# A change to a kernel

A Trainium2 kernel in raw Bass. Each change is traced through the code before it is run; then its result is given, and at the end why.

## The inputs

From the reference program:

~~~python
D_MODEL = 2048
BATCH = 1
SEQ = 256
DEPTH = 1
DILATED_GROUPS = ((128, 1), (512, 4), (2048, 16))
N_ATTN_GROUPS = len(DILATED_GROUPS)
HEADS_PER_GROUP = 4
HEAD_DIM = 128
N_ATTN_HEADS = N_ATTN_GROUPS * HEADS_PER_GROUP
QKV_W = N_ATTN_HEADS * HEAD_DIM
ATTN_OUT = HEADS_PER_GROUP * HEAD_DIM
REL_BUCKETS = 32
REL_MAX_DIST = 2048
D_INNER = 2 * D_MODEL
SSM_HEAD_DIM = 64
SSM_HEADS = D_INNER // SSM_HEAD_DIM
SSM_GROUPS = 8
HEADS_PER_SSM_GROUP = SSM_HEADS // SSM_GROUPS
D_STATE = 128
CONV_K = 4
CHUNK = 128
CONV_DIM = D_INNER + 2 * SSM_GROUPS * D_STATE
D_FF = ((8 * D_MODEL // 3 + 255) // 256) * 256
SPLITS = (QKV_W, QKV_W, QKV_W, D_INNER, CONV_DIM, SSM_HEADS, D_MODEL, D_MODEL)
N_IN = sum(SPLITS)
EPS = 1e-6
BRANCH_WIDTH = D_MODEL // 2
N_BRANCH = 3
PLE_DIM = 256
NORM_EPS = 1e-6
LRU_BLOCK = 64
LRU_BLOCKS = BRANCH_WIDTH // LRU_BLOCK
CONV_WIDTH = 4
LRU_C = 8.0
NSA_HEADS = BRANCH_WIDTH // HEAD_DIM
NSA_KV_HEADS = 2
CMP_BLOCK = 32
CMP_STRIDE = 16
def setup_inputs(seed=0):
    out = dict(first_inputs(seed))
    for name, value in second_inputs(seed + 1).items():
        if name != "x":
            out[name + "_2"] = value
    return out
def setup_inputs(seed=0):
    import zlib
    import numpy as np
    out = dict(_drawn_inputs(seed))
    spreads = {}
    factors = {'b_mod': 3.621,
     'conv_b': 8.0,
     'd_skip': 4.404,
     'ssm_norm_w': 3.161,
     'conv_b_2': 2.744,
     'lru_ba_2': 52.161,
     'lru_bx_2': 22.084,
     'cmp_pos_2': 8.0,
     'nsa_q_gain_2': 8.0,
     'nsa_k_gain_2': 8.0,
     'fox_q_gain_2': 8.0,
     'fox_k_gain_2': 8.0}
    for name, (base, spread) in spreads.items():
        noise = np.random.default_rng([zlib.crc32(name.encode()), seed]).standard_normal(out[name].shape)
        drawn = base * np.exp(spread * noise) if base else spread * noise
        out[name] = jnp.asarray(drawn.astype(out[name].dtype))
    for name, factor in factors.items():
        out[name] = (out[name] * factor).astype(out[name].dtype)
    return out
~~~

## The kernel

This version passes the check below. Parts that the changes do not touch are left out, as marked.

~~~python
from contextlib import ExitStack
import numpy as np
import concourse.bass as bass
from concourse import mybir
F32 = mybir.dt.float32
F32R = mybir.dt.float32r
ALU = mybir.AluOpType
ACT = mybir.ActivationFunctionType
AX = mybir.AxisListType
P = 128
S = 256
D = 2048
# ... lines 13 to 36 left out
CST = [
    ("c", 16), ("bmod", 96), ("n1", 16), ("n2", 16), ("fin", 16), ("cw", 48 * 4), ("cb", 48),
    ("dtb", 1), ("alog", 1), ("dsk", 32), ("ssmn", 32), ("rel", 12),
# ... lines 40 to 55 left out
def first_and_second_block(nc, w16, w11, wm, cst_d, onehot, xt, pt, wab, cw2, out):
    ctx = ExitStack()
    with ctx:
        BASE = 16512
        CSTB = BASE + 98304
        W = CSTB + 9216
        def sb(name, shape, offset, dt=F32):
            return nc.alloc_sbuf_tensor_at(name, shape, dt, offset=offset)
        def sem(name):
            return ctx.enter_context(nc.semaphore(name))
        raw = sb("raw", [P, 4, 16, P], BASE)
        wlo = sb("wlo", [P, 4, 16, P], BASE, F32R)
        whi = sb("whi", [P, 4, 16, P], BASE + 32768, F32R)
        act2 = sb("act2", [P, DT, 2, S], BASE + 65536, F32R)
# ... lines 70 to 75 left out
        decn = sb("decn", [P, 64], CSTB + 7296)
        gain1 = sb("gain1", [P, DT], CSTB + 7552)
        gain2 = sb("gain2", [P, DT], CSTB + 7616)
        mx = sb("mx", [P, 2, 4], CSTB + 7680)
        nmx = sb("nmx", [P, 2, 4], CSTB + 7712)
        sums = sb("sums", [P, 2, 4], CSTB + 7744)
        rsum = sb("rsum", [P, 2, 4], CSTB + 7776)
        cact = sb("cact", [P, 16], CSTB + 7808)
        aneg = sb("aneg", [P, 1], CSTB + 7872)
        nudge = sb("nudge", [P, 8], CSTB + 7904)
        spl = sb("spl", [P, 8], CSTB + 7936)
        rstd = sb("rstd", [P, S], CSTB + 8192)
        def C(name, a=0, n=1):
            return cst[:, CO[name] + a:CO[name] + a + n]
        def Cd(name, a):
            return cst[:, CO[name] + a:CO[name] + a + 1]
        ident = C("ident", 0, 128)
        xT = sb("xT", [P, DT, S], W)
        sqT = sb("sqT", [P, 4, S], W + 16384)
        mraw_a = sb("mraw_a", [P, 4, 4, 512], W + 36864)
        mraw_b = sb("mraw_b", [P, 4, 4, 512], W + 57344)
        mraw_w = sb("mraw_w", [P, 2, 4, 512], W)
        mraw_c = sb("mraw_c", [P, 2, 4, 512], W + 73728)
        macc = sb("macc", [P, 512], W + 98304)
        macp = sb("macp", [P, 512], W + 100352)
        mraw_s = sb("mraw_s", [P, 1, 4, 512], W + 32768)
        macs = sb("macs", [P, 512], W + 45056)
        cz = sb("cz", [P, 16, 64], W + 69632)
        macd = [sb(f"macd{n}", [P, 512], W + o) for n, o in enumerate((96256, 102400))]
        e0T = sb("e0T", [P, DT, S], W + 73728)
        mraw_x = sb("mraw_x", [P, 2, 4, 512], W + 20480)
        sqX = sb("sqX", [P, DT, S], BASE + 65536)
        p_in = sb("p_in", [P, 2, S], W + 90112)
        p2 = sb("p2", [P, 2, 2, S], W + 92160, F32R)
        p_hi, p_lo = p2[:, :, 0, :], p2[:, :, 1, :]
        qkv = sb("qkv", [P, 36, S], W)
        vnat = sb("vnat", [P, 2, 12, P], W + 36864)
        att2 = sb("att2", [P, 4, 2, S], W + 49152, F32R)
        att_hi, att_lo = att2[:, :, 0, :], att2[:, :, 1, :]
        dtr = sb("dtr", [64, S], W + 57344)
        dts = sb("dts", [64, 6, S], W + 58368)
        biasT = sb("biasT", [P, 2, 3, S], W + 75776)
        lgt = sb("lgt", [P, 2, 4, S], W + 81920)
        pT = sb("pT", [P, 2, 8, P], W + 90112)
# ... lines 120 to 127 stand in the diff
        Z = W + 57344
        ub = sb("ub", [P, 2, 259], Z)
        cv = sb("cv", [P, 2, S], Z + 2080)
        bct = sb("bct", [P, 2, 2, S], Z + 4128)
        xs = sb("xs", [P, 2, 4, S], Z + 8224)
        sz = sb("sz", [P, 4, S], Z + 16416)
        acb = sb("acb", [P, 8, 2, P], Z + 20512)
        dec = sb("dec", [P, 8, 2, P], Z + 28704)
        xdt = sb("xdt", [P, 2, 512], Z + 36896)
        xdd = sb("xdd", [P, 512], Z + 40992)
        st0 = sb("st0", [P, 512], Z + 43040)
        cbm = sb("cbm", [P, 2, P], Z + 45088)
        bnat = sb("bnat", [P, P], Z + 46112)
        accA = sb("accA", [P, DT, S], W + 16384)
        mg2 = sb("mg2", [P, DT, 2, S], W + 59392, F32R)
        mg_hi, mg_lo = mg2[:, :, 0, :], mg2[:, :, 1, :]
        tm = sb("tm", [P, 4, S], W + 92160)
        t2 = sb("t2", [P, 2, S], W + 96256)
        x1 = sb("x1", [P, DT, S], W + 32768)
        SW = S + 2
        uh2 = [sb(f"uh2_{n}", [P, 8, SW], W + o, F32R) for n, o in enumerate((16512, 0))]
        ul2 = [sb(f"ul2_{n}", [P, 8, S], W + o, F32R) for n, o in enumerate((49152, 8256))]
        xq = sb("xq", [P, 3, S], W + 24768)
        sqw = sb("sqw", [P, 2, S], W + 27840)
        nx = sb("nx", [P, 8, S], W + 59392)
        hid2 = sb("hid2", [P, FF_T, 2, S], W, F32R)
        hid_hi, hid_lo = hid2[:, :, 0, :], hid2[:, :, 1, :]
        tf = sb("tf", [P, 4, S], W + 90112)
        hf = sb("hf", [P, 2, S], W + 94208)
        xr = sb("xr", [P, 4, S], W + 98304)
        ssum = sb("ssum", [P, 2, S], W + 96256)
        x2T = sb("x2T", [P, DT, S], W + 49152)
        root3 = sb("root3", [P, S], W + 12288)
        accM = sb("accM", [P, DT, S], W + 16384)
        yb2 = sb("yb2", [P, 8, 2, S], W + 32768, F32R)
        yb_hi, yb_lo = yb2[:, :, 0, :], yb2[:, :, 1, :]
        R2 = W + 49152
        stat = sb("stat", [P, 6, S], R2)
        tm2 = sb("tm2", [P, 4, S], W + 98304)
        t3 = sb("t3", [P, 2, S], W + 102400)
        uc = sb("uc", [P, 8, S], R2 + 20480)
        gl = sb("gl", [P, 8, S], W + 16384)
        lw = sb("lw", [P, 4, S], R2 + 32768)
        LT = [sb(f"lt{i}", [P, 4, S], o) for i, o in enumerate((W + 8192, R2 + 28672))]
# ... lines 172 to 204 left out
        pw = ctx.enter_context(nc.psum_tensor("pw", [P, 6, 512], F32))
# ... lines 206 to 210 left out
        br_d = nc.dram_tensor("br_d", [4, 3 * 512], F32, kind="Internal").ap()
        bw_d = nc.dram_tensor("bw_d", [4, P, 3 * 512], F32, kind="Internal").ap()
# ... lines 213 to 227 left out
        quarter = sem("quarter")
        quarter_hi = sem("quarter_hi")
# ... lines 230 to 241 left out
        brow_mm, brow_ev, brow_st = sem("brow_mm"), sem("brow_ev"), sem("brow_st")
        oneh_in = sem("oneh_in")
# ... lines 244 to 412 left out
        def _(pe):
# ... lines 414 to 473 left out
                    pe.wait_ge(quarter_lo, 4 * n + q + 1)
                    for i in range(3):
                        if q == 0:
                            pe.wait_ge(lo_done, c + i + 1)
                        for k in range(4 * q, 4 * q + 4):
                            wh, wl = whi[:, (c + i) % 4, k, :], wlo[:, (c + i) % 4, k, :]
                            acc = acc_of(e + i)
                            pe.matmul(acc, wh, act_hi[:, k, :], start=k == 0 and i < 2, stop=False, skip_group_check=True)
                            pe.matmul(acc, wh, act_lo[:, k, :], start=False, stop=False, skip_group_check=True)
                            mm = pe.matmul(acc, wl, act_hi[:, k, :], start=False, stop=k == 15, skip_group_check=True)
                        if q == 3:
                            mm.then_inc(used, 2)
            def mod_block(n):
                pe.wait_ge(macc_ok, n + 1)
                if n:
                    pe.wait_ge(mod_ok, n)
                for j in range(4):
                    mm = pe.matmul(pw[:, 5, j:j + 1], MACC[n][:, j * P:(j + 1) * P], ones[:, 0:1], start=True, stop=True)
                mm.then_inc(mod_mm, 1)
            def mod_rows(n, j):
                j0 = 2 if n >= 2 else 0
                if j == j0 and n:
                    pe.wait_ge(macc_ok, n)
                pe.wait_ge(*mod_landed(4 * n + j))
                for k in range(4):
                    mm = pe.matmul(pw[64 * (k % 2):64 * (k % 2) + 64, 0, :], cz[:, 4 * j + k, :], mod_slot(4 * n + j)[:, k, :],
                                   start=j == j0 and k < 2, stop=j == 3 and k >= 2)
                mm.then_inc(mod_used, 1)
            def rms_summed(n, cols, src=ssum[:, :, :].rearrange("p a n -> p (a n)")):
                pe.wait_ge(rq, n)
                pe.matmul(pw[:, 4, 0:cols], ones[:, :], src[:, 0:cols], start=True, stop=True).then_inc(rm, 1)
            def halves(c, e, rhs, kts, ms=1, hs=range(2), last=1):
                pe.wait_ge(lo_done, c + 1)
                for h in hs:
                    n = 8 // kts // ms
                    for r in range(n):
                        eh = e + (h * n + r)
                        if eh >= 2:
                            pe.wait_ge(*out_of(eh - 1))
                        for m in range(ms):
                            for k in range(kts):
                                kk = 8 * h + (r * ms + m) * kts + k
                                x2 = rhs(k)
                                acc = accp[:, eh % 2, m * S:(m + 1) * S]
                                mm = product(acc, whi[:, c % 4, kk, :], wlo[:, c % 4, kk, :], x2, k == 0, k == kts - 1, False)
# ... lines 519 to 524 stand in the diff
                mod_rows(0, j)
            halves(C0["ple"], E0["ple"], lambda k: p2[:, k], 2, ms=2)
            for j in range(2):
                mod_rows(1, j)
            mod_block(0)
            for j in range(2, 4):
                mod_rows(1, j)
# ... lines 532 to 537 stand in the diff
                    quarters(10)
                    quarters(11)
                    continue
                n = 2 * q + 2
                if q == 0:
                    embed(1)
                for j in range(2, 4):
                    mod_rows(n, j)
                if q == 0:
                    pe.wait_ge(*out_of(8))
                quarters(3 * q + 1)
                mod_block(n)
                for j in range(2, 4):
                    mod_rows(n + 1, j)
                mod_block(n + 1)
                if q == 0:
                    pe.wait_ge(rv, 1)
                quarters(3 * q + 2)
            for c in range(C0["qkv"], C0["gs"]):
                e = E0["qkv"] + c - C0["qkv"]
                chunk(c, e, acts, after={E0["qkv"]: E0["qs"] + 6, E0["qkv"] + 1: E0["qs"] + 8}.get(e))
# ... lines 559 to 569 stand in the diff
            for n in range(6):
                if n >= 2:
                    pe.wait_ge(tp_ev, n - 1)
                for m in range(2):
                    for t in range(2):
                        mm = pe.transpose(pw[:, 4 + n % 2, (2 * m + t) * P:(2 * m + t + 1) * P],
                                          qkv[:, 24 + 2 * n + m, t * P:(t + 1) * P], ident)
                mm.then_inc(tp_mm, 1)
# ... lines 578 to 586 stand in the diff
                    mm = pe.matmul(flat[:, g * S:g * S + nk], qkv[:, 4 * g + j, q * P:(q + 1) * P],
                                   qkv[:, 12 + 4 * g + j, 0:nk], start=True, stop=True)
                mm.then_inc(aL, 1)
            def turn(u):
                j, q = UNITS[u]
                pe.wait_ge(aB, u + 1)
                if u:
                    pe.wait_ge(aC, u)
                flat = pw[:, 2:4, :].rearrange("p b n -> p (b n)")
                for g in range(3):
                    for t in range(q + 1):
                        mm = pe.transpose(flat[:, (2 * g + t) * P:(2 * g + t + 1) * P],
                                          lgt[:, u % 2, g, t * P:(t + 1) * P], ident)
                mm.then_inc(aT, 1)
            def values(u):
                j, q = UNITS[u]
                pe.wait_ge(aC, u + 1)
                if u:
                    pe.wait_ge(aF, u)
                else:
                    pe.wait_ge(tp_ev, 6)
                n = 0
                for g in range(3):
                    for t in range(q + 1):
                        n += 1
                        mm = pe.matmul(pw[:, 4, 0:P], vnat[:, t, 4 * g + j, :], pT[:, u % 2, 2 * g + t, :],
                                       start=n == 1, stop=n == 3 * (q + 1))
                mm.then_inc(aO, 1)
            gs_chunk(1)
            logits(0)
            gs_chunk(2)
            for u in range(8):
                if u + 1 < 8:
                    logits(u + 1)
                for c in GS[u][1:]:
                    gs_chunk(c - 1)
                if u:
                    values(u - 1)
                gs_chunk(GS[u][-1])
                turn(u)
            values(7)
            pe.wait_ge(dt_ex, 1)
            pe.wait_ge(aA, 8)
            for t in range(2):
                pe.transpose(pw[:, 0, 64 * t:64 * t + 64], dts[:, 0, t * P:(t + 1) * P], ident[0:64, 0:64])
# ... lines 632 to 843 left out
            def att_logits(b):
# ... lines 845 to 851 left out
                for r in range(4):
# ... lines 853 to 858 left out
                    if kind == 3:
                        mm = pe.matmul(o, nudge[:, h:h + 1].to_broadcast([P, P]), zf[:, 0:n], start=False, stop=True)
# ... lines 861 to 922 left out
                if c >= 18 and c % 2 == 0:
                    pe.wait_ge(*out_of(E0["fx"] + c))
                    transposes([fx[:, c - 2, :], fx[:, c - 1, :]], c // 2 - 1)
            attention(NSA_B, len(BATCH), "b")
            for n in range(16, 24):
                branch_chunk("b", n)
            for c in range(8):
                chunk(C0["fg"] + c, E0["fg"] + c, acts)
            for n in range(24):
                branch_chunk("c", n)
            merged2 = lambda k: m2_2[:, k]
            pe.wait_ge(m2_ok, 1)
            sixteen("w2", merged2, late(merged2, 15, acts_ok, 8), {8: lambda: rms_summed(4, S, sqF[:, 0, :])})
            pe.wait_ge(h_ok, 1)
            sixteen("pg", acts, late(acts, 15, h_ok, 2))
        @block.scalar
        def _(act):
            def hi(c):
                if c >= CHUNKS:
                    return
                act.wait_ge(raw_in[c % 4], c // 4 * 16 + 16)
                if c >= 4:
                    act.wait_ge(used, 2 * (c - 4) + 2)
                k = KFO if C0["fo"] <= c < C0["lx"] else 16
                act.activation(whi[:, c % 4, 0:k, :], raw[:, c % 4, 0:k, :], ACT.Copy).then_inc(hi_done, 1)
            def split_hi(c):
                hi(c + 1)
            def take(c, e, out, func=ACT.Copy, n=S, rows=P, **kw):
                act.wait_ge(used, 2 * (c + SHARED[e]) + 2)
                bank, half = REGION[e]
                act.activation(out, accp[0:rows, bank, half * S:half * S + n], func, **kw).then_inc(evac, 1)
            def root(n, o, v):
                act.wait_ge(rv, n)
                act.activation(o, v, ACT.Sqrt).then_inc(rs, 1)
            LN = {"n": 0}
            def inverse_root(o, v, t, scale=1.0, bias=None):
                kw = {} if bias is None else {"bias": bias}
                LN["n"] += 1
                act.activation(t, v, ACT.Ln, scale=scale, **kw).then_inc(ln_ok, 1)
                return LN["n"], lambda: act.activation(o, t, ACT.Exp, scale=-0.5)
            def log_root(n, o, v, t):
                act.wait_ge(rv, n)
                count, finish = inverse_root(o, v, t)
                act.wait_ge(ln_ok, count)
# ... lines 967 to 972 stand in the diff
            act.activation(sqX[:, 8:16, :], xT[:, 8:16, :], ACT.Square).then_inc(e_sq, 1)
# ... lines 974 to 979 stand in the diff
                act.activation(act_hi[:, t, :], src[:, t, :] if src is not nx else nx[:, wide(n % 2, 4), :], ACT.Copy).then_inc(quarter_hi, 1)
            def mod_copy(n):
                act.wait_ge(mod_used, 4 * n + 4)
                act.activation(MACC[n][:, :], pw[:, 0, :], ACT.Copy).then_inc(macc_ok, 1)
            hi(0)
            hi(1)
            def embed_take(c, h):
                act.wait_ge(used, 2 * (C0["ple"] + c) + h + 1)
                for r in range(2):
                    m = 8 * c + 4 * h + 2 * r
                    act.activation(e0T[:, m:m + 2, :], accp[:, r, :].rearrange("p (m n) -> p m n", m=2), ACT.Copy).then_inc(evac, 1)
            root(1, rstd[:, :], sqT[:, 0, :])
            mod_copy(0)
            embed_take(0, 0)
            embed_take(0, 1)
            hi(C0["qs"])
# ... lines 996 to 1001 stand in the diff
                hi(c + 1)
                if q == 0:
                    embed_take(1, 1)
                    act.wait_ge(*out_of(8))
                    act.dma_start(e_d, e0T[:, :, :].rearrange("p k n -> p (k n)")).then_inc(e_st, 16)
# ... lines 1007 to 1012 stand in the diff
                for i in range(4 * g, 4 * g + 4):
                    act.activation(qkv[:, i, :], QACC[i], ACT.Copy).then_inc(evac, 1)
                if g == 0:
                    hi(C0["qkv"] + 1)
            for c in range(C0["qkv"], C0["dt"]):
# ... lines 1018 to 1034 stand in the diff
                split_hi(C0["gs"] + c + 1)
                take(C0["gs"] + c, E0["gs"] + c, gsb[:, c % 8, :], ACT.Sigmoid)
                if c % 4 == 3:
                    n = c // 4
                    act.wait_ge(*out_of(E0["gs"] + c + 1))
                    if n:
                        act.wait_ge(gs_st, 16 * n)
# ... lines 1042 to 1050 stand in the diff
                               pw[:, 4 + n % 2, :].rearrange("p (m t d) -> p m t d", m=2, t=2),
                               ACT.Copy).then_inc(tp_ev, 1)
            def bias(u):
                j, q = UNITS[u]
                nk = P * (q + 1)
                src = bass.AP(tensor=bw_d.tensor, offset=bw_d.offset + j * P * 1536 + 255 - P * q,
                              ap=[[1535, P], [512, 3], [1, nk]])
                act.dma_start(biasT[:, u % 2, :, 0:nk], src).then_inc(bias_in[u % 2], 16)
            gs_take(1)
            act.wait_ge(brow_st, 80)
            bias(0)
            gs_take(2)
            act.wait_ge(ac_ok, 1)
            act.activation(dts[:, 2, 0:P], dts[:, 2, 0:P], ACT.Exp).then_inc(dt_ex, 1)
            act.dma_start(ac_d.rearrange("g (r n) -> (g r) n", r=8), dts[:, 1, :]).then_inc(ac_st, 16)
            for u in range(8):
                if u + 1 < 8:
                    if u:
                        act.wait_ge(aA, u)
                    bias(u + 1)
                j, q = UNITS[u]
                act.wait_ge(aA, u + 1)
                act.activation(lgt[:, u % 2, 0:3, 0:P * (q + 1)], lgt[:, u % 2, 0:3, 0:P * (q + 1)], ACT.Exp,
                               bias=nmx[:, u % 2, 0:1], accum_out=sums[:, u % 2, 0:1]).then_inc(aX, 1)
                for c in GS[u]:
                    gs_take(c)
                act.wait_ge(aT, u + 1)
                if u >= 2:
                    act.wait_ge(aO, u - 1)
                flat = pw[:, 2:4, :].rearrange("p b n -> p (b n)")
                act.activation(pT[:, u % 2, 0:6, :].rearrange("p (g t) n -> p g t n", t=2)[:, :, 0:q + 1, :],
                               flat[:, 0:768].rearrange("p (g t n) -> p g t n", g=3, t=2)[:, :, 0:q + 1, :],
                               ACT.Copy).then_inc(aC, 1)
            act.wait_ge(gs_st, 64)
            act.wait_ge(ac_st, 16)
            def group(i, h, gg):
                g = 4 * h + gg + 2 * i
                ph = f"ssm{h}"
                act.wait_ge(y_ev, 4 * g + 1)
                act.dma_start(acb[:, :, :, :].rearrange("p r t n -> p (r t n)"),
                              ac_d[one(g), :].to_broadcast([P, 2048])).then_inc(acb_in, 16)
                for j in range(10):
                    c, e = C0[ph] + 10 * gg + j + 20 * i, E0[ph] + 10 * gg + j + 20 * i
                    if j or g % 4 == 0:
                        split_hi(c + 1)
# ... lines 1096 to 1106 left out
                    if j == 2 and g % 4:
                        act.wait_ge(y_sc, deferred(g - 1))
                        act.activation(y_hi[:, wide((g - 1) % 4, 4), :], sz[:, :, :], ACT.Copy).then_inc(y_h, 1)
# ... lines 1110 to 1112 left out
                    if j == 9:
                        act.wait_ge(s0_mm, g + 1)
                        act.activation(st0[:, :], pw[:, 2, :], ACT.Copy).then_inc(s0_ev, 1)
# ... lines 1116 to 1145 left out
            for c in range(4):
                split_hi(C0["ap"] + c + 1)
                for h in range(2):
                    act.wait_ge(used, 2 * (C0["ap"] + c) + h + 1)
                    act.activation(accA[:, 4 * c + 2 * h:4 * c + 2 * h + 2, :],
                                   accp[:, (E0["ap"] + 2 * c + h) % 2, :].rearrange("p (m n) -> p m n", m=2),
                                   ACT.Copy).then_inc(evac, 1)
# ... lines 1153 to 1173 left out
            def unnormed(j):
                act.wait_ge(*out_of(E0["wo"] + j + 1))
                act.activation(sqw[:, j % 2, :], x1[:, j, :], ACT.Square)
                act.activation(uh2[j // 8][:, j % 8, 0:S], x1[:, j, :], ACT.Copy, scale=gain2[:, one(j)]).then_inc(u_hi, 1)
# ... lines 1178 to 1204 left out
            def out_tile(n):
                act.wait_ge(*out_of(E0["fo"] + n + 1))
                act.activation(act_hi[:, n, :], xr[:, n % 4, :], ACT.Copy, scale=lcon[:, n // 8, n % 8:n % 8 + 1]).then_inc(u_hi, 1)
# ... lines 1208 to 1231 left out
            def branch_take(ph, n):
                split_hi(C0["br" + ph] + n + 1)
                if n % 3 < 2:
# ... lines 1235 to 1241 left out
                    take(C0["br" + ph] + n, E0["br" + ph] + n // 3 * 4 + n % 3, tm2[:, m % 4, :], ACT.Sigmoid,
                         bias=C("b2", B2["mg" + ph] + m))
            def gate_take(ph, t):
# ... lines 1245 to 1250 left out
                take(C0[ph] + t, E0[ph] + t, tm2[:, t % 4, :], ACT.Silu, bias=C("b2", B2[ph] + t))
# ... lines 1252 to 1260 left out
            for j in range(8):
# ... lines 1262 to 1265 left out
                take(c, e, gl[:, j, :], ACT.Silu, bias=C("b2", B2["lg"] + j))
                if j % 4 == 2:
# ... lines 1268 to 1270 left out
                    for t in range(4):
                        ins = act.activation(la[:, t, :], lr[:, t, :], ACT.Exp, scale=lcon[:, 4, 4 * i + t:4 * i + t + 1])
                    ins.then_inc(lru_e, 1)
                if j % 4 == 1:
# ... lines 1275 to 1277 left out
                    for t in range(4):
                        act.activation(lr[:, t, :], pw[:, t, 0:S], ACT.Sigmoid, bias=C("ba", 4 * i + t))
                        ins = act.activation(li[:, t, :], pw[:, t, S:2 * S], ACT.Sigmoid, bias=C("bx", 4 * i + t))
                    ins.then_inc(lru_g, 1)
# ... lines 1282 to 1285 left out
            take(c, e, zf[:, :], ACT.Identity, bias=C("b2", B2["bf"]))
# ... lines 1287 to 1302 left out
            for c in range(20):
# ... lines 1304 to 1311 left out
                take(C0["nq"] + c, E0["nq"] + c, nk[:, c, :], ACT.Identity, bias=C("b2", B2["nq"] + c))
# ... lines 1313 to 1319 left out
            act.activation(hc[:, :, :, :].rearrange("p x m n -> p (x m n)"), pw[:, 4, 0:120], ACT.Copy).then_inc(hct_ev, 1)
            branch_take("a", 0)
            def copy_out(n, dst):
                act.wait_ge(tp_mm, n + 1)
                act.activation(dst.rearrange("p t m d -> p m t d"),
                               pw[:, 2 + n % 2, :].rearrange("p (m t d) -> p m t d", m=2, t=2), ACT.Copy).then_inc(tp_ev, 1)
            act.wait_ge(kc_mm, 1)
            act.activation(kcT[:, :], pw[:, 0, 0:30], ACT.Copy)
            act.activation(kcs[:, 0, :], pw[:, 0, 0:30], ACT.Square).then_inc(hq, 1)
            act.activation(vcn[:, :, :].rearrange("p a n -> p (a n)"), pw[0:15, 1, 0:256], ACT.Copy).then_inc(kc_ev, 1)
# ... lines 1330 to 1333 left out
            def attention(b0, b1, ph):
                for b in range(b0, b1):
# ... lines 1336 to 1339 left out
                    for r in range(4):
                        kw = {"accum_out": sums[:, b % 2, r:r + 1]} if kind else {}
                        ins = act.activation(l[:, r, 0:n], l[:, r, 0:n], ACT.Exp, bias=nmx[:, b % 2, r:r + 1], **kw)
                    ins.then_inc(aX, 1)
# ... lines 1344 to 1350 left out
                    act.activation(pt[0:rows, :, 0:k, :],
                                   pw[0:rows, 2:4, :].rearrange("p b (r t n) -> p (b r) t n", r=2, t=2)[:, :, 0:k, :],
                                   ACT.Copy).then_inc(aC, 1)
# ... lines 1354 to 1361 left out
            for c in range(25):
# ... lines 1363 to 1371 left out
                if c < 24:
                    take(C0["fx"] + c, E0["fx"] + c, fx[:, c, :], ACT.Identity, bias=C("b2", B2["fx"] + c))
# ... lines 1374 to 1397 left out
        def _(dve):
# ... lines 1399 to 1440 left out
            def mod_piece(m):
# ... lines 1442 to 1445 left out
                for k in range(4):
                    a = 4 * j + k
                    if a == 0:
                        ins = dve.tensor_scalar(acc[:, :], src[:, 0, :], cact[:, 0:1], None, ALU.mult)
                    else:
                        ins = dve.scalar_tensor_tensor(acc[:, :], src[:, k, :], cact[:, a:a + 1], acc[:, :], ALU.mult, ALU.add)
                    if k < 3:
                        dve.drain()
                ins.then_inc(mod_used, 1)
# ... lines 1455 to 1458 left out
            def mod_half(n):
                acc = macd[n % 2]
                for j in range(2):
                    src = mod_slot(4 * n + j)
                    dve.wait_ge(*mod_landed(4 * n + j))
                    for k in range(4):
# ... lines 1465 to 1467 left out
                        else:
                            ins = dve.scalar_tensor_tensor(acc[:, :], src[:, k, :], cact[:, a:a + 1], acc[:, :], ALU.mult, ALU.add)
                        if k < 3:
                            dve.drain()
                    ins.then_inc(mod_used_d, 1)
# ... lines 1473 to 1476 left out
            def mod_finish(n):
                dve.wait_ge(mod_mm, n + 1)
                b = MORDER[n]
                dve.tensor_tensor(modT[:, 4 * b:4 * b + 4], pw[:, 5, 0:4], C("bmod", 4 * b, 4), ALU.add).then_inc(mod_ok, 1)
# ... lines 1481 to 1520 left out
            def modulate(m, src, gain, norm, sh, sc):
# ... lines 1522 to 1525 left out
                for k in range(4 * m, 4 * m + 4):
                    ins = dve.tensor_scalar(src[:, k, :], src[:, k, :], gain[:, k:k + 1], modT[:, sh + k:sh + k + 1],
                                            ALU.mult, ALU.add)
                ins.then_inc(quarter, 1)
# ... lines 1530 to 1545 left out
            for m in range(4):
                dve.tensor_tensor(xT[:, 4 * m:4 * m + 4, :], xT[:, 4 * m:4 * m + 4, :],
                                  rstd[:, :].rearrange("p (a n) -> p a n", a=1).to_broadcast([P, 4, S]), ALU.mult)
            for q in range(4):
                c = C0["qs"] + 3 * q
                mod_finish(2 * q)
                lo(c)
                mod_finish(2 * q + 1)
                modulate(q, xT, gain1, C("n1", 0, 16), 0, 16)
                low_quarter(q, xT)
                if q == 3:
                    dve.drain().then_inc(acts_ok, 1)
                lo(c + 1)
                lo(c + 2)
                if q < 3:
                    mod_half(2 * q + 2)
                if q < 3:
                    mod_half(2 * q + 3)
            lo(C0["qkv"])
            lo(C0["qkv"] + 1)
            for c in range(C0["qkv"], C0["dt"]):
                split_lo(c + 1)
                ride(c)
                e = E0["qkv"] + c - C0["qkv"]
                add(c, e, qkv[:, 12 + c - C0["qkv"], :])
            split_lo(C0["gs"])
            dve.wait_ge(used, 2 * C0["dt"] + 2)
            dve.tensor_reduce(dtr[:, :], accp[0:64, 0, :].rearrange("p (a n) -> p n a", a=2), AX.X, ALU.add).then_inc(summed, 1)
            dve.drain()
            dve.tensor_scalar(dtr[:, :], dtr[:, :], C("dtb")[0:64, :], None, ALU.add)
            dve.drain()
            dve.wait_ge(*out_of(E0["gs"]))
            softplus(dtr[:, :], [dts[:, k, :] for k in (1, 2, 3, 4)], dts[:, 0, :], 2)
            split_lo(C0["gs"] + 1)
            dve.tensor_scalar(aneg[0:64, :], aneg[0:64, :], -1.0, None, ALU.mult)
            dve.drain()
            dve.tensor_scalar(dts[:, 3, :], dts[:, 0, :], aneg[0:64, 0:1], None, ALU.mult)
            dve.memset(dts[:, 4, :], 1.0)
            dve.drain()
            for t in range(2):
                dve.tensor_tensor_scan(dts[:, 1, t * P:(t + 1) * P], dts[:, 4, 0:P], dts[:, 3, t * P:(t + 1) * P],
                                       0.0, ALU.mult, ALU.add)
            dve.drain()
            dve.tensor_scalar(dts[:, 2, 0:P], dts[:, 1, 0:P], dts[:, 1, P - 1:P], -1.0, ALU.subtract, ALU.mult).then_inc(ac_ok, 1)
            def biased(u):
                j, q = UNITS[u]
                nk = P * (q + 1)
                dve.wait_ge(aL, u + 1)
# ... lines 1594 to 1601 stand in the diff
                dve.drain()
                dve.tensor_reduce(mx[:, u % 2, 0:1], l, AX.XY, ALU.max)
                dve.drain()
                dve.tensor_scalar(nmx[:, u % 2, 0:1], mx[:, u % 2, 0:1], -1.0, None, ALU.mult).then_inc(aA, 1)
            def moved(u):
                j, q = UNITS[u]
                dve.wait_ge(aO, u + 1)
                dve.tensor_copy(ovec[:, u % 2, :], pw[:, 4, 0:P]).then_inc(aF, 1)
                dve.drain()
                pair(att_hi[:, j, q * P:(q + 1) * P], att_lo[:, j, q * P:(q + 1) * P], ovec[:, u % 2, :])
            split_lo(C0["gs"] + 2)
            split_lo(C0["gs"] + 3)
            biased(0)
            for u in range(8):
                if u + 1 < 8:
                    biased(u + 1)
                j, q = UNITS[u]
                l = lgt[:, u % 2, 0:3, 0:P * (q + 1)]
                dve.wait_ge(aX, u + 1)
                dve.reciprocal(rsum[:, u % 2, 0:1], sums[:, u % 2, 0:1])
                dve.drain()
                dve.tensor_scalar(l, l, rsum[:, u % 2, 0:1], None, ALU.mult).then_inc(aB, 1)
                for c in GS[u][1:]:
                    split_lo(C0["gs"] + c)
                if u:
                    moved(u - 1)
                split_lo(C0["gs"] + GS[u][-1] + 1)
            moved(7)
            dve.wait_ge(dt_mm, 1)
            dve.tensor_copy(dtn[:, :, :].rearrange("p t h -> p (t h)"), pw[:, 0, 0:128])
            dve.tensor_copy(acn[:, :, :].rearrange("p t h -> p (t h)"), pw[:, 0, 128:256])
            dve.wait_ge(ac_st, 16)
            dve.tensor_copy(decn[:, :], pw[:, 0, 256:320]).then_inc(dt_ev, 1)
            for n in range(2):
                dve.memset(ub[:, n, 0:3], 0.0).then_inc(conv_d, 1)
            dve.drain()
            def norm_sums(g):
                v = xdd[:, 0:S]
                dve.wait_ge(ssq_mm, 4 * g + 4)
                dve.tensor_scalar(v, pw[:, 5, 0:S], 1.0 / 512, EPS, ALU.mult, ALU.add)
                dve.drain()
                dve.reciprocal(st0[:, 0:S], v).then_inc(ssq_v, 1)
            def norm_scale(g):
                dve.wait_ge(ssq_r, g + 1)
                newton(rstd[:, :], xdd[:, 0:S], xdd[:, S:2 * S])
                for t in range(4):
                    ins = dve.scalar_tensor_tensor(sz[:, t, :], sz[:, t, :], Cd("ssmn", 4 * g + t), rstd[:, :],
                                                   ALU.mult, ALU.mult)
                return ins
            def group(i, h, gg):
# ... lines 1652 to 1655 left out
                def convolve(j):
# ... lines 1657 to 1662 left out
                    for k in range(1, 4):
                        dve.drain()
                        ins = dve.scalar_tensor_tensor(o, u[:, k:k + S], Cd("cw", tile * 4 + k), o, ALU.mult, ALU.add)
                    ins.then_inc(conv_d, 1)
                def stepped(t):
                    dve.wait_ge(xt_mm, 4 * g + t + 1)
                    dve.tensor_tensor(xdt[:, :, t * P:(t + 1) * P].rearrange("p c (r n) -> p c r n", r=2),
                                      pw[:, XT[t], 0:S].rearrange("p (c r n) -> p c r n", c=2, r=2),
                                      dtn[:, :, span(gv * 8 + 2 * t, 2)].rearrange("p c (r a) -> p c r a", a=1).to_broadcast([P, 2, 2, 64]), ALU.mult).then_inc(xt_ev, 1)
                for j in range(10):
# ... lines 1673 to 1686 left out
                    if j == 3:
                        dve.wait_ge(cb_mm, g + 1)
                        dve.tensor_tensor(cbm[:, :, :], pw[:, 0, 0:S].rearrange("p (t n) -> p t n", t=2),
                                          C("tri01", 0, 128).rearrange("p (a n) -> p a n", a=1).to_broadcast([P, 2, P]), ALU.mult)
                        dve.tensor_copy(bnat[:, :], pw[:, 0, 256:384]).then_inc(cb_ev, 1)
                        dve.drain()
                    if j == 4:
                        dve.wait_ge(dec_ex, 2 * g + 1)
                        dve.tensor_tensor(dec[:, :, :, :].rearrange("p r t n -> p r (t n)"), dec[:, :, :, :].rearrange("p r t n -> p r (t n)"),
                                          cbm[:, :, :].rearrange("p t n -> p (t n)").rearrange("p (a n) -> p a n", a=1).to_broadcast([P, 8, S]),
                                          ALU.mult).then_inc(m_ok, 1)
                    if j == 5:
                        dve.wait_ge(dec_ex, 2 * g + 2)
                        dve.tensor_tensor(acb[:, :, 1, :], acb[:, :, 1, :],
                                          bc[:, 1, P:S].rearrange("p (a n) -> p a n", a=1).to_broadcast([P, 8, P]),
# ... lines 1702 to 1704 left out
                    if j == 8:
                        dve.drain()
                        dve.tensor_tensor(xdd[:, :].rearrange("p (r n) -> p r n", r=8),
                                          xdt[:, 0, :].rearrange("p (r n) -> p r n", r=8),
                                          decn[:, wide(gv, 8)].rearrange("p (r a) -> p r a", a=1).to_broadcast([P, 8, 64]),
# ... lines 1710 to 1744 left out
            dve.tensor_scalar(lcon[:, 0, :], C("lam", 0, 8), -1.0, None, ALU.mult)
# ... lines 1746 to 1760 left out
            for j in range(16):
# ... lines 1762 to 1767 left out
                if j:
                    ins = gate_a(j - 1)
            ins.then_inc(mg_ok, 1)
            gate_a(15)
            dve.drain().then_inc(acts_ok, 1)
            def scale_shift(h, t):
                dve.scalar_tensor_tensor(gain2[:, t], modT[:, 64 + t.start:64 + t.stop], 1.0, C("n2", t.start, t.stop - t.start), ALU.add, ALU.mult)
# ... lines 1775 to 1813 left out
            wide_rstd = rstd[:, :].rearrange("p (a n) -> p a n", a=1).to_broadcast([P, 4, S])
            def normed_fi(m):
# ... lines 1816 to 1818 left out
                for k in range(4):
                    a = 4 * m + k
                    ins = dve.tensor_scalar(nx[:, t.start + k, :], nx[:, t.start + k, :], gain2[:, one(a)], modT[:, 48 + a:49 + a],
                                            ALU.mult, ALU.add)
                ins.then_inc(quarter, 1)
# ... lines 1824 to 1857 left out
            for j in range(2 * FF_T):
# ... lines 1859 to 1870 left out
                if j % 2:
                    ins = hidden(j // 2)
                    if j == 2 * FF_T - 3:
                        ins.then_inc(hid_ok, 1)
            dve.drain().then_inc(acts_ok, 1)
            dve.memset(ssum[:, :, :], 0.0)
            dve.tensor_tensor(lcon[:, 0:2, :].rearrange("p a k -> p (a k)"), C("fin", 0, 16), C("ln2", 0, 16), ALU.mult)
# ... lines 1878 to 1912 left out
            ins = dve.memset(ub2[:, :, 0:3], 0.0)
# ... lines 1914 to 1952 left out
            def conv2(t):
                u, o = ub2[:, t % 4:t % 4 + 1, :], uc[:, one(t), :]
                dve.tensor_scalar(o, u[:, :, 0:S], Cd("cw2", t * 4), Cd("cb2", t), ALU.mult, ALU.add)
                for k in range(1, 4):
                    dve.drain()
                    ins = dve.scalar_tensor_tensor(o, u[:, :, k:k + S], Cd("cw2", t * 4 + k), o, ALU.mult, ALU.add)
                ins.then_inc(post, 1)
# ... lines 1960 to 1969 left out
            for i in range(2):
# ... lines 1971 to 1989 left out
                for t in range(4):
# ... lines 1991 to 1994 left out
                    ins = pair(yb_hi[:, 4 * i + t, :], yb_lo[:, 4 * i + t, :], g)
                ins.then_inc(lru_y, 1)
# ... lines 1997 to 1999 left out
            def branch_post(ph, n):
                split_lo(C0["br" + ph] + n + 1)
                if n % 3 == 2:
                    for h in range(2):
# ... lines 2004 to 2012 left out
                        if ph == "c":
                            dve.drain()
                            ins = pair(m2_hi[:, m, :], m2_lo[:, m, :], o)
                            if m == 14:
                                ins.then_inc(m2_ok, 1)
# ... lines 2018 to 2020 left out
            dve.tensor_scalar(C("gnq"), C("gnq"), ATT_SCALE, None, ALU.mult)
            dve.tensor_scalar(C("gfq"), C("gfq"), ATT_SCALE, None, ALU.mult)
            dve.drain()
            def head_norm(n, tiles, gain):
                dve.wait_ge(hr, n + 1)
                newton(hr_[:, :], hv_[:, :], ht_[:, :])
                ins = dve.scalar_tensor_tensor(tiles, tiles, gain, hr_[:, :], ALU.mult, ALU.mult)
                dve.drain().then_inc(hn_ok, 1)
            def block_tokens():
                for x in range(2):
                    for v in range(2):
                        src = nk[:, 8 + 2 * x + v, :].rearrange("p (c t) -> p t c", t=16)
                        for r in range(2):
                            dve.tensor_tensor(kp[:, x, 16 * r:16 * r + 16, 15 * v:15 * v + 15], src[:, :, r:r + 15],
                                              C("pos", 32 * x + 16 * r, 16).rearrange("p (t a) -> p t a", a=1).to_broadcast([P, 16, 15]),
# ... lines 2036 to 2039 left out
            for c in range(2, 20):
                split_lo(C0["nq"] + c + 1)
                if c - 3 in NSA_N:
                    n = NSA_N.index(c - 3)
                    head_norm(n, two(nk, c - 3), C("gnq") if n < 4 else C("gnk"))
# ... lines 2045 to 2061 left out
            dve.scalar_tensor_tensor(kcT[:, :], kcT[:, :], C("gnk"), kcs[:, 1, :], ALU.mult, ALU.mult)
            dve.drain().then_inc(hn_ok, 1)
            branch_post("a", 1)
            def att_bias(b):
# ... lines 2066 to 2072 left out
                mask = (C("tri", 0, 256) if q else C("tri", 128, 128)) if kind else C("cmask", 15 * q, 15)
# ... lines 2074 to 2076 left out
                else:
                    dve.tensor_tensor(l, flat, mask.rearrange("p (a n) -> p a n", a=1).to_broadcast([P, 4, n]), ALU.add)
# ... lines 2079 to 2082 left out
            def att_scale(b):
# ... lines 2084 to 2088 left out
                if kind == 0:
                    dve.tensor_tensor(l, l, C("cmask", 30 + 15 * q, 15).rearrange("p (a n) -> p a n", a=1).to_broadcast([P, 4, 15]), ALU.mult)
# ... lines 2091 to 2100 left out
                for r in range(4):
                    ins = dve.tensor_scalar(l[:, r, :], l[:, r, :], r_[:, r:r + 1], None, ALU.mult)
                ins.then_inc(aB, 1)
# ... lines 2104 to 2145 left out
            for c in range(24):
# ... lines 2147 to 2150 left out
                if 3 <= c < 19 and c % 2:
                    n = (c - 3) // 2
                    head_norm(7 + n, two(fx, 2 * n), C("gfq") if n < 4 else C("gfk"))
# ... lines 2154 to 2159 left out
            for n in range(24):
# ... lines 2161 to 2163 left out
                if n % 3 == 2:
                    for k in range(n // 3 * 2, n // 3 * 2 + 2):
                        dve.scalar_tensor_tensor(x2T[:, k, :], x2T[:, k, :], C("fin", k), root3[:, :], ALU.mult, ALU.mult)
            dve.drain().then_inc(acts_ok, 1)
            for j in range(16):
# ... lines 2169 to 2182 left out
                ins = pair(act_hi[:, j, :], act_lo[:, j, :], x2T[:, j, :])
                if j >= 14:
                    ins.then_inc(h_ok, 1)
            def finish(m):
                o = t3[:, m % 2, :]
                dve.scalar_tensor_tensor(o, eT[:, m, :], C("pleg", m), rstd[:, :], ALU.mult, ALU.mult)
# ... lines 2189 to 2225 left out
def pack(a):
# ... lines 2227 to 2287 left out
    put("rel", np.concatenate([f("rel_bias"), np.full((1, 12), NEG, np.float32)]))
# ... lines 2289 to 2315 left out
    return {"w16": w16, "w11": w11, "wm": wm, "cst": cst, "onehot": distance_buckets(),
            "xt": feature_major(f("x")[0]), "pt": feature_major(f("p_2")[0, 0]), "wab": wab, "cw2": cw2}
_NAMES = ["w16", "w11", "wm", "cst", "onehot", "xt", "pt", "wab", "cw2"]
# ... lines 2319 to 2331 left out
~~~

## The check

Each version is built for the chip and then run in the instruction-level simulator with its race detector on. The run must end, and the outputs must be finite and agree with the reference within bounds. A version can fail by a data race, a semaphore race, a deadlock, NaN or inf, wrong values, a read of memory that it has not written, or a refusal by the build. The simulator fills memory that was never written with NaN and refuses most reads of bytes that still belong to an earlier tile.

## Change 1, to the kernel above

~~~diff
--- before.py
+++ after.py
@@ -120,8 +120,8 @@
         ovec = sb("ovec", [P, 2, P], W + 64512)
         gsb = sb("gsb", [P, 8, S], W + 65536)
         gsr = sb("gsr", [P, 8, S], W + 49152)
-        brow = sb("brow", [4, 3, 512], W + 98304)
-        oneh = sb("oneh", [33, 3, 512], W + 81920)
+        brow = sb("brow", [4, 3, 512], BASE + 81920)
+        oneh = sb("oneh", [33, 3, 512], BASE + 88064)
         y2 = sb("y2", [P, 16, 2, S], W, F32R)
         y_hi, y_lo = y2[:, :, 0, :], y2[:, :, 1, :]
         accS = sb("accS", [P, DT, S], W + 32768)
@@ -519,6 +519,10 @@
                     mm.then_inc(used, last if h else 1)
             pe.wait_ge(ones_ok, 1)
             pe.wait_ge(cz_ok, 1)
+            pe.wait_ge(oneh_in, 16)
+            for g in range(3):
+                mm = pe.matmul(pw[0:4, 1 + g, :], C("rel", 4 * g, 4)[0:33, :], oneh[0:33, g, :], start=True, stop=True)
+            mm.then_inc(brow_mm, 1)
             pe.wait_ge(p_ok, 1)
             rms_summed(1, S, sqX[:, 0, :])
             for j in range(4):
@@ -532,6 +536,7 @@
             mod_block(1)
             embed = lambda h: halves(C0["ple"] + 1, E0["ple"] + 4, lambda k: p2[:, k], 2, ms=2, hs=(h,), last=3)
             embed(0)
+            pe.wait_ge(brow_ev, 1)
             for q in range(4):
                 quarters(3 * q)
                 if q == 3:
@@ -559,11 +564,7 @@
                 if c in MSUM:
                     mod_block(MSUM[c])
             pe.wait_ge(*out_of(E0["qs"] + 12))
-            pe.wait_ge(oneh_in, 16)
             pe.wait_ge(mod_ok, 13)
-            for g in range(3):
-                mm = pe.matmul(pw[0:4, g, :], C("rel", 4 * g, 4)[0:33, :], oneh[0:33, g, :], start=True, stop=True)
-            mm.then_inc(brow_mm, 1)
             def gs_chunk(c):
                 chunk(C0["gs"] + c, E0["gs"] + c, acts)
             gs_chunk(0)
@@ -578,9 +579,7 @@
             def logits(u):
                 j, q = UNITS[u]
                 nk = P * (q + 1)
-                if u == 0:
-                    pe.wait_ge(brow_ev, 1)
-                else:
+                if u:
                     pe.wait_ge(aA, u)
                 flat = pw[:, 0:2, :].rearrange("p b n -> p (b n)")
                 for g in range(3):
@@ -967,6 +966,7 @@
                 finish().then_inc(rs, 1)
             def warm_root():
                 act.activation(spl[:, 0:1], ones[:, 0:1], ACT.Ln)
+            act.dma_start(oneh[:, :, :], onehot).then_inc(oneh_in, 16)
             act.wait_ge(cst_in, 16)
             act.activation(cact[:, :], C("c", 0, 16), ACT.Silu).then_inc(cact_ok, 1)
             act.wait_ge(x_in, 16)
@@ -974,6 +974,12 @@
             for n in range(2):
                 act.activation(nudge[:, n:n + 1], C("c", n, 1), ACT.Copy).then_inc(silu_d, 1)
             act.activation(nudge[:, 2:3], C("c"), ACT.Copy).then_inc(s0_ev, 1)
+            act.wait_ge(brow_mm, 1)
+            for g in range(3):
+                ins = act.activation(brow[:, g, :], pw[0:4, 1 + g, :], ACT.Copy)
+            ins.then_inc(brow_ev, 1)
+            act.wait_ge(brow_ev, 1)
+            act.dma_start(br_d, brow[:, :, :].rearrange("j g n -> j (g n)")).then_inc(brow_st, 16)
             def hi_quarter(n, src):
                 act.wait_ge(quarter, n + 1)
                 t = slice(4 * (n % 4), 4 * (n % 4) + 4)
@@ -996,6 +1002,8 @@
             mod_copy(1)
             for q in range(4):
                 c = C0["qs"] + 3 * q
+                if q == 0:
+                    act.wait_ge(brow_st, 16)
                 hi_quarter(q, xT)
                 if q == 0:
                     embed_take(1, 0)
@@ -1007,6 +1015,8 @@
                 hi(c + 2)
                 if q < 3:
                     hi(c + 3)
+            for j in range(4):
+                act.dma_start(bw_d[j], br_d[j:j + 1, :].to_broadcast([P, 1536])).then_inc(brow_st, 16)
             hi(C0["qkv"])
             for g in range(3):
                 act.wait_ge(used, 2 * (C0["qs"] + 9 + g) + 2)
@@ -1018,17 +1028,10 @@
                 split_hi(c + 1)
             act.wait_ge(e_st, 16)
             act.wait_ge(mod_ok, 13)
-            act.dma_start(oneh[:, :, :], onehot).then_inc(oneh_in, 16)
             split_hi(C0["dt"] + 1)
             act.wait_ge(spx, 1)
             act.activation(dts[:, 2, :], dts[:, 1, :], ACT.Exp, scale=-1.0).then_inc(spe, 1)
             act.activation(aneg[0:64, :], C("alog")[0:64, :], ACT.Exp).then_inc(spe, 1)
-            act.wait_ge(brow_mm, 1)
-            for g in range(3):
-                ins = act.activation(brow[:, g, :], pw[0:4, g, :], ACT.Copy)
-            ins.then_inc(brow_ev, 1)
-            act.wait_ge(brow_ev, 1)
-            act.dma_start(br_d, brow[:, :, :].rearrange("j g n -> j (g n)")).then_inc(brow_st, 16)
             def gs_take(c):
                 if c % 4 == 0 and c >= 8:
                     act.wait_ge(gs_st, 16 * (c // 4 - 1))
@@ -1042,9 +1045,6 @@
                     act.dma_start(gs_d[:, n * 4 * S:(n + 1) * 4 * S],
                                   gsb[:, n % 2 * 4:n % 2 * 4 + 4, :].rearrange("p k n -> p (k n)")).then_inc(gs_st, 16)
             gs_take(0)
-            act.wait_ge(brow_st, 16)
-            for j in range(4):
-                act.dma_start(bw_d[j], br_d[j:j + 1, :].to_broadcast([P, 1536])).then_inc(brow_st, 16)
             for n in range(6):
                 act.wait_ge(tp_mm, n + 1)
                 act.activation(vnat[:, :, 2 * n:2 * n + 2, :].rearrange("p t m d -> p m t d"),
@@ -1594,8 +1594,6 @@
                 dve.wait_ge(bias_in[u % 2], 16 * (u // 2 + 1))
                 if u >= 2:
                     dve.wait_ge(aT, u - 1)
-                else:
-                    dve.wait_ge(brow_ev, 1)
                 flat = pw[:, 0:2, :].rearrange("p b n -> p (b n)")[:, 0:768].rearrange("p (g n) -> p g n", g=3)[:, :, 0:nk]
                 l = lgt[:, u % 2, 0:3, 0:nk]
                 dve.scalar_tensor_tensor(l, flat, ATT_SCALE, biasT[:, u % 2, :, 0:nk], ALU.mult, ALU.add)
~~~

### Trace

**1. The hunks, in order.**
- Buffers: `brow` goes from W+98304 to BASE+81920, `oneh` from W+81920 to BASE+88064.
- PE start: a wait on `oneh_in` and three matmuls into `pw[0:4, 1 + g, :]` (banks 1 to 3), with `brow_mm` +1.
- PE before the quarters: `pe.wait_ge(brow_ev, 1)`.
- PE after the qkv chunks: the old wait and matmuls (banks 0 to 2) go.
- `logits`: the `brow_ev` wait for u = 0 goes.
- ACT start: the `oneh` load is issued first.
- ACT after the `nudge` writes: wait on `brow_mm`, three copies, `brow_ev`, store to `br_d`.
- ACT at q = 0: wait `brow_st` ≥ 16.
- ACT after the quarter loop: four `bw_d` broadcasts, +16 each.
- ACT later: the old load, copies, store, wait and broadcasts go.
- DVE `biased`: the `brow_ev` wait for u < 2 goes.

**2. New bytes.** `brow` takes 3·512·4 = 6144 bytes, BASE+81920 to 88064. `oneh` takes the same, 88064 to 94208. `sqX` takes 16·256·4 = 16384 from BASE+65536 and ends exactly at 81920, so the early squares miss both. `whi` ends at 65536. `act2` takes 32768 from BASE+65536 and contains both: 2048 bytes per k-tile put `brow` on tiles 8 to 10 and `oneh` on 11 to 13. Every printed buffer at BASE is accounted for; lines 70 to 75 and 172 to 204 are left out.

**3. Does `act2` get written while the staging is live?** `hi_quarter(q)` writes tiles 4q to 4q+3, so q = 2 is the first to touch `brow` (tiles 8 to 11, also the first tile of `oneh`). ACT has by then executed `act.wait_ge(brow_st, 16)` at q = 0, met only when the store has fully read `brow`. The Trainium skill's DMA page says the full 16 means all data landed. `oneh` was last read by the matmuls, and ACT waited on `brow_mm` earlier. On DVE, `low_quarter` writes the low halves. Its waits are left out, but a low half is formed from `act_hi`, whose write carries `quarter_hi` after the `brow_st` wait. The printed order supports both engines.

**4. First reads of the new operands.** `oneh` rows 0 to 32 are filled by the DMA, and PE waits `oneh_in` 16 before reading `oneh[0:33, g, :]`. The other operand is `C("rel", 4 * g, 4)[0:33, :]` in `cst`. Does PE know that `cst` has landed? ACT waits `cst_in` 16, makes `cact` and increments `cact_ok`; `cz` is the [P, 16, 64] stationary operand of `mod_rows`, the spread of that vector, and PE waits `cz_ok` just before. The chain is transitive if the writer of `cz` waits on `cact_ok`; those lines are left out, but `cz` has no other printed source. `ident` and other constants do not enter. Shapes are legal: [33, 4] against [33, 512] gives 4 × 512 fp32, one bank each.

**5. Can the start deadlock?** ACT now stops at `brow_mm` before `hi(0)`. PE needs `ones_ok`, `cz_ok`, `oneh_in`. The last comes from ACT's first instruction. Before the stop ACT has issued `cact_ok`, `e_sq`, `silu_d` and `s0_ev`; nothing of PE's precedes its own first waits except definitions. So a cycle needs the writer of `cz` or `ones` to wait on `hi_done` or later ACT work before signalling. That producer is in left-out lines, so its order is not shown. No printed line makes `cz` depend on a weight split; its data depend on `cact` alone. The other half closes: PE stops on `brow_ev` before quarters, and ACT raises it needing only `brow_mm`, issued earlier by PE.

**6. PSUM at the start.** Between the matmuls and the `brow_ev` wait PE uses bank 4 (`rms_summed`), bank 0 (`mod_rows`), bank 5 (`mod_block`) and `accp`. ACT's three `brow` copies meanwhile read banks 1 to 3. The PSUM page forbids two engines in one bank and quadrant together; these sets are disjoint. Twelve `QACC` halves need six banks; banks 0 and 5 are in use by the modulation, leaving banks 1 to 4 and the two of `accp`, so quarters do enter 1 to 3. They start after `brow_ev` 1, which rides on the last of ACT's three copies; ACT is FIFO, so the earlier copies are done too.

**7. The store and the semaphores.** ACT waits its own `brow_ev` 1, then stores; `brow_st` reaches 16. The q = 0 wait for 16 has only that DMA outstanding, since the broadcasts are issued after the loop. So four broadcasts read a landed `br_d`. The total is 16 + 4·16 = 80, and `act.wait_ge(brow_st, 80)` before `bias(0)` needs all five. No count can be met by a mixture. `oneh_in` and `brow_mm` each have one increment.

**8. `logits(0)` without `brow_ev`.** It writes banks 0 and 1. Bank 1 was last read by ACT's `QACC` copies, closed by the kept `pe.wait_ge(*out_of(E0["qs"] + 12))`. Bank 0 was the `mod_rows` bank, drained before the kept `mod_ok` 13 is reached. The old matmuls overwrote banks 0 to 2 behind just these two waits. `turn(0)` writes banks 2 and 3, whose last readers are again `QACC` copies. The q tiles it reads are covered by the same `out_of`.

**9. `biased(0)` and `biased(1)` without `brow_ev`.** DVE writes `lgt`, W+81920 to 90112, over the tail of `e0T` (73728 to 90112) and of `mraw_c`. The `e_d` store reads `e0T`, and the old wait supplied order after `e_st`. Does anything now? DVE still waits `bias_in[u % 2]` for 16. ACT issues those DMAs in `bias(0)` and `bias(1)`, after `act.wait_ge(e_st, 16)` and `act.wait_ge(mod_ok, 13)`. The order is carried through. The former `oneh` no longer lives under `lgt`, which was the other need. `biasT` (75776 to 81920) is filled behind the same ACT waits. The `flat` read is ordered by `aL`.

**10. Vacated places.** W+98304 held `brow` over `macc` and `macp`; leaving it removes a writer. The `bw_d` broadcasts now run beside weight traffic on DRAM rows nobody else uses. The table values are the same: `rel` by `oneh`, copied, stored, broadcast.

**11. Weighing.** No fault is found in the printed lines. The riskiest new access is the staging inside `act2`, closed by `act.wait_ge(brow_st, 16)` before `hi_quarter(0)`; next is the dropped DVE wait, closed by `bias_in`. The residual doubt is the unseen producer of `cz_ok`, where a dependence on `hi(0)` would hang the start. The forecast is a pass.

Verdict before the run: it passes the check (chance of passing: 84 in 100).

### Result

The version passed the check. It also gave the right result on a Trainium2 chip.

## Why change 1 passed

A near version failed with a data race:

~~~text
RaceCondition: Single-core race (core 0)
WRITE(act2_52) without proper synchronization with prior op READ(brow_99) that updates brow_st to 16, but this WRITE only waited on brow_st >= 0. The prior op is SDMA packets on HWDGE queue of Activation (qActDynamicHW) engines 0,1,2,3 (#1 on engine 0).
Prior Instruction I-24522 : ACT DMACopy wait:S[brow_ev]>=1 out=[dt.float32@br_d_set:[[1536, 4], [1, 1536]]] in=[dt.float32@brow_99_set:[[1536, 4], [1, 1536]]] queue=qActDynamicHW mode=Copy oob_is_err=True cce_op=AluOpType.bypass single_packet=False ant_dge_precooked=True  update:S[brow_st]+=16
[cut]
~~~

From that version to this one:

~~~diff
--- before.py
+++ after.py
@@ -1003,4 +1003,6 @@
             for q in range(4):
                 c = C0["qs"] + 3 * q
+                if q == 0:
+                    act.wait_ge(brow_st, 16)
                 hi_quarter(q, xT)
                 if q == 0:
@@ -1014,5 +1016,4 @@
                 if q < 3:
                     hi(c + 3)
-            act.wait_ge(brow_st, 16)
             for j in range(4):
                 act.dma_start(bw_d[j], br_d[j:j + 1, :].to_broadcast([P, 1536])).then_inc(brow_st, 16)
~~~

`brow` occupies BASE+81920 to 88064. `act2` starts at BASE+65536 with 2048 bytes per k-tile, so `brow` lies on tiles 8 to 10, and `hi_quarter(2)` writes tiles 8 to 11. The store `act.dma_start(br_d, brow...)` reads those bytes on SDMA engines after ACT has moved on, so ACT's queue order does not protect them. What does is `act.wait_ge(brow_st, 16)` at `q == 0`, ahead of every `hi_quarter`: the Trainium skill's DMA page says only the full 16 shows that a DMA has finished.

The near version had that wait after the quarter loop. There it protected the `bw_d` broadcasts' read of `br_d`, but not the reuse of `brow`. The message pairs READ(brow_99) by the store with WRITE(act2_52) that "only waited on brow_st >= 0". Its printed part does not name the writing instruction; likely it is the `hi_quarter(2)` copy. Moving the wait up serves both needs.

`oneh`, on tiles 11 to 13, is closed by `act.wait_ge(brow_mm, 1)`, since its only printed readers are the three PE matmuls. The rule comes from the message and the DMA page. The chip's right result is reported separately.

The trace in hindsight. Step 3 decided it: it placed the tiles and closed the store's read with the `q == 0` wait. Step 8 is false in "behind just these two waits": the old matmuls stood behind three, `out_of`, `pe.wait_ge(oneh_in, 16)` and `mod_ok` 13. Its conclusion survives, as the other two waits remain.

Step 3 on `low_quarter`, steps 4 and 5 on `cz`, and step 6 on the `QACC` banks rested on left-out lines or inference. The pass settles the simulator's view of them: no start hang, no race, no unwritten read.

To carry over. When a DMA's source buffer is moved into memory that compute later overwrites, find the first overwriting loop trip and check that the DMA's full completion wait stands before it, not merely before the DMA's result is read.
